# A change to a kernel

A Trainium2 kernel in Tile. Each change is traced through the code before it is run; then its result is given, and at the end why.

## The inputs

From the reference program:

~~~python
D_MODEL = 1024
BATCH = 1
SEQ = 1024
DEPTH = 1
N_MEM = 256
EPS = 1e-6
NEG_INF = -1e30
D_FF = 2816
N_HEADS_A = 8
D_QK = 64
D_V = 64
Q_LORA = 256
KV_LORA = 256
N_IDX = 4
D_IDX = 64
TOPK_MAX = 256
Q_BLOCK = 128
CONV_CH = 512
CONV_WIDTH = 31
N_HEADS_M = 4
D_HEAD_M = 128
N_BRANCH = 3
SPLITS = (Q_LORA, KV_LORA, D_IDX, N_IDX, 2 * CONV_CH, N_HEADS_M * D_HEAD_M, N_BRANCH * D_MODEL)
D_IN = sum(SPLITS)
kernel_name = "hybrid_dsa_conformer_memory_block"
_drawn_inputs = setup_inputs
def setup_inputs(seed: int = 0) -> dict:
    key = jax.random.key(seed)
    ks = iter(jax.random.split(key, 40))
    def dense(shape, fan_in):
        return jax.random.normal(next(ks), (DEPTH,) + shape, jnp.float32) * (fan_in ** -0.5)
    def gain(n):
        return 1.0 + 0.02 * jax.random.normal(next(ks), (DEPTH, n), jnp.float32)
    def bias(n):
        return 0.02 * jax.random.normal(next(ks), (DEPTH, n), jnp.float32)
    x = jax.random.normal(next(ks), (BATCH, SEQ, D_MODEL), jnp.float32)
    mem = jax.random.normal(next(ks), (BATCH, N_MEM, D_MODEL), jnp.float32)
    return {
        "x": x, "mem": mem,
        "ffn1_pre_g": gain(D_MODEL), "ffn1_post_g": gain(D_MODEL),
        "ffn1_w_gu": dense((D_MODEL, 2 * D_FF), D_MODEL), "ffn1_w_down": dense((D_FF, D_MODEL), D_FF),
        "mix_pre_g": gain(D_MODEL), "mix_post_g": gain(D_MODEL),
        "w_in": dense((D_MODEL, D_IN), D_MODEL),
        "q_norm_g": gain(Q_LORA), "kv_norm_g": gain(KV_LORA),
        "w_uq": dense((Q_LORA, N_HEADS_A * D_QK), Q_LORA),
        "w_uk": dense((KV_LORA, N_HEADS_A, D_QK), KV_LORA),
        "w_uv": dense((KV_LORA, N_HEADS_A, D_V), KV_LORA),
        "w_idx_q": dense((Q_LORA, N_IDX * D_IDX), Q_LORA),
        "idx_ln_g": gain(D_IDX), "idx_ln_b": bias(D_IDX),
        "w_dsa_o": dense((N_HEADS_A * D_V, D_MODEL), N_HEADS_A * D_V),
        "w_dw": dense((CONV_WIDTH, CONV_CH), CONV_WIDTH), "b_dw": bias(CONV_CH),
        "conv_ln_g": gain(CONV_CH), "conv_ln_b": bias(CONV_CH),
        "w_conv_out": dense((CONV_CH, D_MODEL), CONV_CH),
        "mem_norm_g": gain(D_MODEL),
        "w_mem_kv": dense((D_MODEL, 2 * N_HEADS_M * D_HEAD_M), D_MODEL),
        "w_mem_o": dense((N_HEADS_M * D_HEAD_M, D_MODEL), N_HEADS_M * D_HEAD_M),
        "w_out": dense((D_MODEL, D_MODEL), D_MODEL),
        "ffn2_pre_g": gain(D_MODEL), "ffn2_post_g": gain(D_MODEL),
        "ffn2_w_gu": dense((D_MODEL, 2 * D_FF), D_MODEL), "ffn2_w_down": dense((D_FF, D_MODEL), D_FF),
    }
def setup_inputs(seed=0):
    import zlib
    import numpy as np
    out = dict(_drawn_inputs(seed))
    spreads = {}
    factors = {'ffn1_pre_g': 2.982,
     'ffn1_post_g': 4.151,
     'mix_post_g': 11.235,
     'q_norm_g': 4.911,
     'kv_norm_g': 8.0,
     'idx_ln_g': 5.5,
     'idx_ln_b': 5.389,
     'conv_ln_g': 29.592,
     'conv_ln_b': 34.56,
     'mem_norm_g': 8.0,
     'ffn2_pre_g': 23.153,
     'ffn2_post_g': 33.824,
     'b_dw': 5.812}
    for name, (base, spread) in spreads.items():
        noise = np.random.default_rng([zlib.crc32(name.encode()), seed]).standard_normal(out[name].shape)
        drawn = base * np.exp(spread * noise) if base else spread * noise
        out[name] = __import__('jax').numpy.asarray(drawn.astype(out[name].dtype))
    for name, factor in factors.items():
        out[name] = (out[name] * factor).astype(out[name].dtype)
    return out
~~~

## The kernel

This version passes the check below.

~~~python
from collections import deque
from contextlib import ExitStack
import concourse.bass as bass
import concourse.tile as tile
from concourse import mybir
from concourse.masks import make_identity
F32 = mybir.dt.float32
F32R = mybir.dt.float32r
BF16 = mybir.dt.bfloat16
I32 = mybir.dt.int32
AF = mybir.ActivationFunctionType
OP = mybir.AluOpType
AX = mybir.AxisListType
PSUM = bass.MemoryType.PSUM
P = 128
T = 1024
D = 1024
NT = T // P
KT = D // P
FF = 2816
NF = FF // P
NMEM = 256
EPS = 1e-6
NEG = -1e30
TOPK = 256
SLOTS = 50
C_U, C_QM, C_G = 580, 1604, 2116
H_A, DH = 8, 64
TAPS = 31
FIRST = TOPK // P
FILL_E = 0.7
FILL_M = 1.7
FILL_A = (0.7, 0.7)
LATE = 3
AHEAD = 3
ON_ACT = (1, 2, 3, 5)
SEL = list(range(FIRST, NT))
class Kern:
    def __init__(self, ctx, tc, A, out):
        self.tc, self.nc, self.A, self.out = tc, tc.nc, A, out
        nc = self.nc
        self.const = ctx.enter_context(tc.tile_pool(name="const", bufs=1))
        self.small = ctx.enter_context(tc.tile_pool(name="small", bufs=4))
        self.R = ctx.enter_context(tc.tile_pool(name="blocks", bufs=1))
        ps = ctx.enter_context(tc.tile_pool(name="psum", bufs=1, space=PSUM))
        self.free_slots, self.owner, self.rings = deque(range(SLOTS)), {}, {}
        self.pt = ps.tile([P, 8, 512], F32, name="banks")
        self.ident = self.const.tile([P, P], F32, name="ident")
        make_identity(nc, self.ident)
        self.S = {}
        dram = lambda name, shape, dt=F32: tc.dram_tile(shape, dt, name=name)
        self.x1 = dram("x1_spill", [T, D])
        self.x2 = dram("x2_spill", [T, D])
        self.sig = dram("gate_spill", [3, KT, P, T])
        self.qk = dram("qk_spill", [8, 2, P, T])
        self.vs = dram("v_spill", [NT, P, 1024])
        self.qm = dram("qm_spill", [4, P, T])
        self.mkv = dram("mkv_spill", [2, P, T])
        self.br = dram("branch_spill", [4, 2, P, T])
    def blk(self, name, shape, dt=F32):
        i = self.free_slots.popleft()
        t = self.R.tile(list(shape), dt, name=name, tag=f"s{i}")
        self.owner[id(t)] = (i, t)
        return t
    def free(self, *tiles, first=False):
        for t in tiles:
            if isinstance(t, (list, tuple)):
                self.free(*t, first=first)
            elif t is not None:
                (self.free_slots.appendleft if first else self.free_slots.append)(self.owner.pop(id(t))[0])
    def ring(self, **kw):
        for name, k in kw.items():
            self.rings[name] = deque(self.free_slots.popleft() for _ in range(k))
    def drop(self, *names, first=False):
        for n in names:
            (self.free_slots.extendleft if first else self.free_slots.extend)(self.rings.pop(n))
    def rt(self, ring, name, shape, dt=F32):
        q = self.rings[ring]
        i = q.popleft()
        q.append(i)
        return self.R.tile(list(shape), dt, name=name, tag=f"s{i}")
    def sm(self, name, n, dt=F32, bufs=4):
        return self.small.tile([P, n], dt, name=name, tag=name, bufs=bufs)
    def junk(self, shape, e="a"):
        n = shape[-1] if len(shape) == 2 else shape[1] * shape[2]
        j = self.small.tile([P, 1024], BF16, name="junk" + e, tag="junk" + e, bufs=1)[:, :n]
        return j if len(shape) == 2 else j.rearrange("p (a b) -> p a b", a=shape[1])
    def banks(self, **kw):
        self.bk = {n: deque(v) for n, v in kw.items()}
    def bank(self, group):
        q = self.bk[group]
        i = q.popleft()
        q.append(i)
        return self.pt[:, i] if isinstance(i, int) else self.pt[:, i[0]:i[0] + len(i)]
    def split(self, hi, lo, raw):
        self.nc.scalar.activation(hi, raw, AF.Copy)
        self.nc.vector.tensor_sub(lo, raw, hi.bitcast(F32))
    def weight(self, name, src, shape, ring="w", raw="wr"):
        raw = self.rt(raw, name + "r", shape)
        self.nc.sync.dma_start(raw, src)
        if ring:
            hi, lo = self.rt(ring, name + "h", shape, F32R), self.rt(ring, name + "l", shape, F32R)
        else:
            hi, lo = self.blk(name + "h", shape, F32R), self.blk(name + "l", shape, F32R)
        self.split(hi, lo, raw)
        return hi, lo
    def mm3(self, out, a, b, start, stop):
        mm = self.nc.tensor.matmul
        self.first = mm(out, a[0], b[0], start=start, stop=False)
        mm(out, a[0], b[1], start=False, stop=False)
        return mm(out, a[1], b[0], start=False, stop=stop)
    def bcast(self, name, *vecs):
        t = self.blk(name, [P, 1024])
        o = 0
        for v in vecs:
            n = v.shape[0]
            self.nc.sync.dma_start(t[:, o:o + n], v[None, :].to_broadcast([P, n]))
            o += n
        return t
    def rstd(self, ss, n, name):
        nc = self.nc
        w = ss.shape[1]
        v = self.sm(name + "v", w)
        nc.vector.tensor_scalar(v, ss, 1.0 / n, EPS, op0=OP.mult, op1=OP.add)
        nc.scalar.activation(v, v, AF.Sqrt)
        r = self.sm(name + "i", w)
        nc.vector.reciprocal(r, v)
        return r
    def rms(self, x, n, name="rn"):
        ss = self.sm(name + "s", 1)
        self.nc.scalar.activation(self.junk(x.shape), x, AF.Square, accum_out=ss)
        return self.rstd(ss, n, name)
    def norm_T(self, *a):
        self.run(self.norm_then_T(*a))
    def norm_then_T(self, x, g, xh, xl, col, kk, tp_group):
        nc = self.nc
        r = self.rms(x, D)
        xn = self.rt("xt", "xn", [P, D])
        nc.vector.scalar_tensor_tensor(xn, x, r, g, op0=OP.mult, op1=OP.mult)
        self.filled = None
        yield
        for k in range(0, KT, 4):
            tp = self.bank(tp_group).rearrange("p (a b) -> p a b", a=4)
            for q in range(4):
                tr = nc.tensor.transpose(tp[:, q], xn[:, (k + q) * P:(k + q + 1) * P], self.ident)
                if k == q == 0:
                    self.behind(tr, self.filled)
            for q in range(0, 4, kk):
                b = (k + q) // kk
                self.split(xh[b][:, :, col:col + P], xl[b][:, :, col:col + P], tp[:, q:q + kk])
    def new_x(self):
        return [[self.blk("xh", [P, 2, 512], F32R) for _ in range(4)],
                [self.blk("xl", [P, 2, 512], F32R) for _ in range(4)]]
    def xs(self, X, c, k, lo=0, n=512):
        return tuple(X[c][s][k // 2][:, k % 2, lo:lo + n] for s in range(2))
    def post(self, t, y, gpost, c, resid, dest):
        nc = self.nc
        xo = self.rt("xt", "xres", [P, D])
        nc.sync.dma_start(xo, resid[t * P:(t + 1) * P])
        r = self.rms(y, D)
        t1 = y if len(y.shape) == 2 else self.rt("xt", "t1", [P, D])
        t1v = t1 if len(y.shape) == 2 else t1.rearrange("p (a b) -> p a b", a=2)
        gv = gpost if len(y.shape) == 2 else gpost.rearrange("p (a b) -> p a b", a=2)
        nc.vector.scalar_tensor_tensor(t1v, y, r, gv, op0=OP.mult, op1=OP.mult)
        nc.vector.scalar_tensor_tensor(xo, t1, c, xo, op0=OP.mult, op1=OP.add)
        nc.sync.dma_start(dest[t * P:(t + 1) * P], xo)
        return xo
    def ffn(self, X, w_gu, w_dn, done, xt):
        nc = self.nc
        self.banks(two=[(0, 1), (2, 3)], one=[4, 5, 6, 7])
        self.ring(h=4, sg=2)
        y = [self.blk("y", [P, D]) for _ in range(NT)]
        late = []
        def down(t, parts, j):
            s = slice((t % 4) * P, (t % 4 + 1) * P)
            for c in range(2):
                cs = slice(c * 512, c * 512 + 512)
                py = self.bank("one")
                for z, (hT, wd) in enumerate(parts):
                    h = hT[t // 4]
                    self.mm3(py, (h[:, 0, s], h[:, 1, s]), (wd[0][:, cs], wd[1][:, cs]), z == 0, z == len(parts) - 1)
                if j == 0:
                    nc.vector.tensor_copy(y[t][:, cs], py)
                else:
                    nc.vector.tensor_add(y[t][:, cs], py, y[t][:, cs])
        for j in range(NF):
            if j == NF - LATE:
                self.drop("h")
            w = [self.weight("w", w_gu[:, o + j * P:o + (j + 1) * P].rearrange("(k p) f -> p k f", p=P), [P, KT, P])
                 for o in (0, FF)]
            hT = []
            for c in range(2):
                pg = self.bank("two")
                for g in range(2):
                    for k in range(KT):
                        self.mm3(pg[:, g], (w[g][0][:, k], w[g][1][:, k]), self.xs(X, c, k), k == 0, k == KT - 1)
                sg = self.rt("sg", "sg", [P, 2, 512])
                nc.scalar.activation(sg[:, 0], pg[:, 0], AF.Silu)
                nc.vector.tensor_mul(sg[:, 1], pg[:, 1], sg[:, 0])
                h = self.rt("h", "h", [P, 2, 512], F32R) if j < NF - LATE else self.blk("h", [P, 2, 512], F32R)
                self.split(h[:, 0], h[:, 1], sg[:, 1])
                hT.append(h)
            wd = self.weight("wd", w_dn[j * P:(j + 1) * P], [P, D], "w" if j < NF - LATE else None)
            if j < NF - LATE:
                for t in range(NT):
                    down(t, [(hT, wd)], j)
            else:
                late.append((hT, wd))
        self.free(X, first=True)
        self.drop("sg", "w")
        self.ring(xt=xt)
        for t in range(NT):
            down(t, late, j)
            if t % 4 == 3:
                self.free([p[0][t // 4] for p in late])
            done(t, y[t])
        self.free([p[1] for p in late])
    def lat_in(self, X, t, W, per, n):
        pc = self.bank("pc")
        c, s = t // 4, (t % 4) * P
        for k in range(KT):
            w, q = W[k // per], k % per
            self.mm3(pc[:, :n], self.xs(X, c, k, s, P), (w[0][:, q], w[1][:, q]), k == 0, k == KT - 1)
        return pc
    def lat_out(self, n, t, tp):
        c, s = t // 4, (t % 4) * P
        if t % 4 == 0:
            self.S.setdefault(n, []).append((self.blk(n + "h", [P, 2, 512], F32R), self.blk(n + "l", [P, 2, 512], F32R)))
        hi, lo = self.S[n][c]
        tv = tp[:, :256].rearrange("p (a b) -> p a b", a=2)
        self.split(hi[:, :, s:s + P], lo[:, :, s:s + P], tv)
    def latents(self, X):
        nc, A, S = self.nc, self.A, self.S
        W = A["w_in"]
        w0 = [self.weight("w", W[k * P:(k + 4) * P, 0:256].rearrange("(k p) f -> p k f", p=P), [P, 4, 256], None, "wr2") for k in (0, 4)]
        gl = self.bcast("glat", A["q_norm_g"], A["kv_norm_g"])
        ln = self.const.tile([P, 2], F32, name="idxln")
        for s in range(2):
            nc.sync.dma_start(ln[s * 64:(s + 1) * 64, 0:1], A["idx_ln_g"][:, None])
            nc.sync.dma_start(ln[s * 64:(s + 1) * 64, 1:2], A["idx_ln_b"][:, None])
        S["widx"] = self.const.tile([P, NT, 4], F32, name="widx")
        self.ring(cn=2)
        for t in range(NT):
            pc = self.lat_in(X, t, w0, 4, 256)
            r = self.rms(pc[:, :256], 256, "lq")
            cn = self.rt("cn", "cn", [P, 512])
            nc.vector.scalar_tensor_tensor(cn[:, :256], pc[:, :256], r, gl[:, :256], op0=OP.mult, op1=OP.mult)
            tp = self.bank("tpc")
            for q in range(2):
                nc.tensor.transpose(tp[:, q * P:(q + 1) * P], cn[:, q * P:(q + 1) * P], self.ident)
            self.lat_out("cq", t, tp)
            yield 2.8
        self.free(w0)
        w1 = [self.weight("w", W[k * P:(k + n) * P, 256:580].rearrange("(k p) f -> p k f", p=P), [P, n, 324], None, "wr2")
              for k, n in ((0, 3), (3, 3), (6, 2))]
        S["ki"] = (self.blk("kih", [P, T], F32R), self.blk("kil", [P, T], F32R))
        for t in range(NT):
            pc = self.lat_in(X, t, w1, 3, 324)
            ki = pc[:, 256:320]
            st = self.sm("lst", 3)
            nc.scalar.activation(self.junk((P, 256)), pc[:, :256], AF.Square, accum_out=st[:, 0:1])
            nc.vector.tensor_scalar(self.junk((P, 64), "v"), ki, 1.0, None, op0=OP.mult, op1=OP.add, accum_out=st[:, 2:3])
            mu = self.sm("lmu", 2)
            nc.vector.tensor_scalar_mul(mu[:, 0:1], st[:, 2:3], -1.0 / 64)
            nc.vector.tensor_scalar_mul(mu[:, 1:2], st[:, 2:3], -2.0 / 64)
            nc.scalar.activation(self.junk((P, 64)), ki, AF.Square, bias=mu[:, 1:2], scale=2.0, accum_out=st[:, 1:2])
            r = self.rstd(st[:, 0:2], 256, "lat")
            cn = self.rt("cn", "cn", [P, 512])
            nc.vector.scalar_tensor_tensor(cn[:, :256], pc[:, :256], r[:, 0:1], gl[:, 256:512], op0=OP.mult, op1=OP.mult)
            for d in range(2):
                nc.vector.tensor_scalar(cn[:, 256 + 64 * d:320 + 64 * d], ki, mu[:, 0:1], r[:, 1:2], op0=OP.add, op1=OP.mult)
            nc.vector.tensor_scalar_mul(S["widx"][:, t], pc[:, 320:324], 1.0 / 16)
            tp = self.bank("tpc")
            for q in range(3):
                nc.tensor.transpose(tp[:, q * P:(q + 1) * P], cn[:, q * P:(q + 1) * P], self.ident)
            self.lat_out("ckv", t, tp)
            ts = slice(t * P, (t + 1) * P)
            kn = cn[:, 384:512]
            nc.vector.tensor_scalar(kn, tp[:, 256:384], ln[:, 0:1], ln[:, 1:2], op0=OP.mult, op1=OP.add)
            self.split(S["ki"][0][:, ts], S["ki"][1][:, ts], kn)
            yield 3.7
        self.free(w1, gl)
        self.drop("cn")
    def proj64(self, w, m, C, c, group):
        pq = self.bank(group)
        for k in range(2):
            self.mm3(pq, (w[0][:, k, m * P:(m + 1) * P], w[1][:, k, m * P:(m + 1) * P]),
                     (C[c][0][:, k], C[c][1][:, k]), k == 0, k == 1)
        return pq
    def index_q(self):
        nc, A, S = self.nc, self.A, self.S
        w = self.weight("wiq", A["w_idx_q"].rearrange("(k p) f -> p k f", p=P), [P, 2, 256], None, "wr2")
        qi = S["qi"] = [self.blk("qi", [P, T], F32R) for _ in range(4)]
        for c in range(2):
            for m in range(2):
                pq = self.proj64(w, m, S["cq"], c, "one")
                cs = slice(c * 512, c * 512 + 512)
                for e in range(2):
                    a, b = (slice(0, 64), slice(64, P)) if e == 0 else (slice(64, P), slice(0, 64))
                    q = qi[2 * m + e]
                    nc.scalar.activation(q[a, cs], pq[a], AF.Copy)
                    nc.vector.tensor_sub(q[b, cs], pq[a], q[a, cs].bitcast(F32))
        self.free(w)
    def scores(self):
        nc, S = self.nc, self.S
        qi = S["qi"]
        self.ring(rl=2)
        sc = S["sc"] = []
        for i in SEL:
            n = (i + 1) * P
            ng = 1 if n <= 512 else 2
            s = self.blk("sc", [P, n])
            for h in range(4):
                pl = self.bank("two")[:, :ng, :n // ng]
                for a in range(ng):
                    for z in range(2):
                        nc.tensor.matmul(pl[:, a], qi[h][:, i * P:(i + 1) * P],
                                         S["ki"][z][:, a * (n // ng):(a + 1) * (n // ng)], start=z == 0, stop=z == 1)
                rl = self.rt("rl", "rl", [P, n])
                nc.scalar.activation(rl.rearrange("p (a b) -> p a b", a=ng), pl, AF.Relu)
                wh = S["widx"][:, i, h:h + 1]
                if h == 0:
                    nc.vector.tensor_scalar_mul(s, rl, wh)
                else:
                    nc.vector.scalar_tensor_tensor(s, rl, wh, s, op0=OP.mult, op1=OP.add)
            self.causal(s[:, i * P:])
            sc.append(s)
            yield 2.6
        self.drop("rl")
        self.free(qi, S["ki"])
    def causal(self, d):
        self.nc.gpsimd.affine_select(out=d, in_=d, compare_op=OP.is_ge, fill=NEG, base=0, pattern=[[-1, P]], channel_multiplier=1)
    def topk(self):
        nc, S = self.nc, self.S
        V = nc.vector
        sc = S["sc"]
        ns = [(i + 1) * P for i in SEL]
        m = len(SEL)
        on_act = set(ON_ACT)
        cst = lambda name, dt=F32, w=m: self.const.tile([P, w], dt, name="tk_" + name)
        order = [q for q in range(m) if q not in on_act] + sorted(on_act)
        nv = m - len(on_act)
        col = {q: z for z, q in enumerate(order)}
        ka, kb, nn = cst("ka"), cst("kb"), cst("nn")
        for q, n in enumerate(ns):
            z = col[q]
            V.memset(ka[:, z:z + 1], float(n - TOPK + 1))
            V.memset(kb[:, z:z + 1], float(2 * TOPK - 1 - n))
            V.memset(nn[:, z:z + 1], float(n))
        cnt, kth, goal, sg, ge, gi = cst("cnt"), cst("kth"), cst("goal"), cst("sg"), cst("ge"), cst("gi", I32)
        thr, cand, neg, zero = cst("thr"), cst("cand"), cst("neg"), cst("zero")
        def count(q, thr_ap, op):
            V.tensor_scalar(self.junk((P, ns[q]), "v"), sc[q], thr_ap, None, op0=op, op1=OP.add, accum_out=cnt[:, col[q]:col[q] + 1])
        def signs(q, bias, scale):
            z = col[q]
            nc.scalar.activation(self.junk((P, ns[q])), sc[q], AF.Sign, bias=bias[:, z:z + 1], scale=scale, accum_out=cnt[:, z:z + 1])
        V.memset(zero, 0.0)
        for q in range(m):
            signs(q, zero, 1.0)
        V.tensor_add(cnt, cnt, nn)
        V.tensor_scalar(ge, cnt, 2.0 * TOPK, None, op0=OP.is_ge)
        V.tensor_scalar(sg, ge, 2.0, -1.0, op0=OP.mult, op1=OP.add)
        V.tensor_mul(kth, ge, kb)
        V.tensor_add(kth, kth, ka)
        V.tensor_copy(goal[:, :nv], kth[:, :nv])
        V.scalar_tensor_tensor(goal[:, nv:], kth[:, nv:], 2.0, nn[:, nv:], op0=OP.mult, op1=OP.subtract)
        for q in order[:nv]:
            V.tensor_scalar_mul(sc[q], sc[q], sg[:, col[q]:col[q] + 1])
        V.memset(thr, 0.0)
        ti, ci, ni = thr.bitcast(I32), cand.bitcast(I32), neg.bitcast(I32)
        for b in range(30, -1, -1):
            V.tensor_scalar(ni[:, nv:], ti[:, nv:], (1 << b) - (1 << 31), None, op0=OP.bitwise_or)
            V.tensor_scalar(ci[:, :nv], ti[:, :nv], 1 << b, None, op0=OP.bitwise_or)
            for q in order:
                if q in on_act:
                    signs(q, neg, sg[:, col[q]:col[q] + 1])
                else:
                    count(q, cand[:, col[q]:col[q] + 1], OP.is_ge)
            V.tensor_tensor(gi, cnt, goal, op=OP.is_ge)
            V.scalar_tensor_tensor(ti, gi, b, ti, op0=OP.logical_shift_left, op1=OP.bitwise_or)
        lo, hi, cy = cst("lo", I32), cst("hi", I32), cst("cy", I32)
        V.tensor_scalar(lo, ti, 0xFFFF, None, op0=OP.bitwise_and)
        V.tensor_scalar(lo, lo, 1, None, op0=OP.add)
        V.tensor_scalar(hi, ti, 16, None, op0=OP.logical_shift_right)
        V.tensor_scalar(cy, lo, 16, None, op0=OP.logical_shift_right)
        V.tensor_tensor(hi, hi, cy, op=OP.add)
        V.tensor_scalar(lo, lo, 0xFFFF, None, op0=OP.bitwise_and)
        V.scalar_tensor_tensor(ci, hi, 16, lo, op0=OP.logical_shift_left, op1=OP.bitwise_or)
        for q in order:
            V.tensor_scalar_mul(sc[q], sc[q], sg[:, col[q]:col[q] + 1])
        for q in order[nv:]:
            count(q, cand[:, col[q]:col[q] + 1], OP.is_ge)
            V.tensor_scalar_mul(sc[q], sc[q], sg[:, col[q]:col[q] + 1])
        V.tensor_tensor(gi[:, nv:], cnt[:, nv:], kth[:, nv:], op=OP.is_ge)
        V.copy_predicated(thr[:, nv:], gi[:, nv:], cand[:, nv:])
        V.tensor_mul(thr, thr, sg)
        V.tensor_scalar_mul(neg, thr, -1.0)
        room = cst("room")
        mask = S["mask"]
        self.ring(tk=2)
        for q in order:
            n = ns[q]
            i, z = SEL[q], col[q]
            t, c, r = (x[:, z:z + 1] for x in (thr, cnt, room))
            signs(q, neg, 1.0)
            e = self.rt("tk", "eq", [P, 2, 1024], BF16)
            eq, sl = e[:, 0, :n], e[:, 1, :n]
            V.tensor_scalar(eq, sc[q], t, None, op0=OP.is_equal)
            pre = self.rt("tk", "pre", [P, n])
            V.tensor_tensor_scan(pre, eq, eq, 0.0, op0=OP.add, op1=OP.bypass)
            V.tensor_sub(r, pre[:, n - 1:], c)
            V.tensor_scalar(r, r, 0.5, TOPK - 0.5 * n, op0=OP.mult, op1=OP.add)
            V.scalar_tensor_tensor(eq, pre, r, eq, op0=OP.is_le, op1=OP.mult)
            V.scalar_tensor_tensor(sl, sc[q], t, eq, op0=OP.is_gt, op1=OP.add)
            V.tensor_scalar(mask[i], sl, -1.0, -NEG, op0=OP.add, op1=OP.mult)
            self.causal(mask[i][:, i * P:])
        self.drop("tk")
        self.free(sc)
    def masks(self):
        nc, S = self.nc, self.S
        packs = S["packs"] = [self.blk("mask", [P, 2048], BF16) for _ in range(3)]
        S["mask"] = [packs[q][:, o:o + (i + 1) * P] for i, (q, o) in enumerate(
            [(0, 0), (0, 128), (0, 384), (0, 768), (0, 1280), (1, 0), (1, 768), (2, 0)])]
        for i in range(FIRST):
            nc.gpsimd.memset(S["mask"][i], 0.0)
            self.causal(S["mask"][i][:, i * P:])
    def proj_w(self, col):
        return self.weight("w", self.A["w_in"][:, col:col + P].rearrange("(k p) f -> p k f", p=P), [P, KT, P])
    def proj(self, X, w, c):
        pp = self.bank("fl")
        for k in range(KT):
            self.filled = self.mm3(pp, (w[0][:, k], w[1][:, k]), self.xs(X, c, k), k == 0, k == KT - 1)
        return pp
    def stored(self, X, col, dest, fn):
        nc = self.nc
        w = self.proj_w(col)
        s = self.rt("st", "st", [P, 2, 512])
        yield
        for c in range(2):
            nc.scalar.activation(s[:, c], self.proj(X, w, c), fn)
            if c == 0:
                yield
        nc.sync.dma_start(dest, s.rearrange("p a b -> p (a b)"))
    def run(self, gen):
        for _ in gen:
            pass
    def gate(self, X, b, f):
        self.run(self.stored(X, C_G + b * D + f * P, self.sig[b, f], AF.Sigmoid))
    def mem_q(self, X, h):
        return self.stored(X, C_QM + h * P, self.qm[h], AF.Copy)
    def glu(self, X, m):
        nc = self.nc
        s = self.rt("st", "sgu", [P, 2, 512])
        t = self.blk("u", [P, T])
        w = self.proj_w(C_U + 512 + m * P)
        for c in range(2):
            nc.scalar.activation(s[:, c], self.proj(X, w, c), AF.Sigmoid)
        w = self.proj_w(C_U + m * P)
        for c in range(2):
            nc.vector.tensor_mul(t[:, c * 512:c * 512 + 512], self.proj(X, w, c), s[:, c])
        return t
    def conv_consts(self):
        nc, A = self.nc, self.A
        raw = self.blk("taps", [P, 512])
        nc.sync.dma_start(raw[:TAPS], A["w_dw"])
        for q, n in enumerate(("b_dw", "conv_ln_g", "conv_ln_b")):
            nc.sync.dma_start(raw[TAPS + q:TAPS + q + 1], A[n][None, :])
        self.cc = self.const.tile([P, 4, TAPS + 3], F32, name="convc")
        tp = self.pt[:, 7].rearrange("p (a b) -> p a b", a=4)
        for m in range(4):
            nc.tensor.transpose(tp[:, m, :TAPS + 3], raw[:TAPS + 3, m * P:(m + 1) * P], self.ident[:TAPS + 3, :TAPS + 3])
        nc.vector.tensor_copy(self.cc, tp[:, :, :TAPS + 3])
        self.free(raw)
    def conv(self, m, u):
        nc = self.nc
        a = self.blk("acc", [P, T])
        nc.vector.tensor_scalar(a, u, self.cc[:, m, TAPS - 1:TAPS], self.cc[:, m, TAPS:TAPS + 1], op0=OP.mult, op1=OP.add)
        for j in range(TAPS - 2, -1, -1):
            s = TAPS - 1 - j
            nc.vector.scalar_tensor_tensor(a[:, s:], u[:, :T - s], self.cc[:, m, j:j + 1], a[:, s:], op0=OP.mult, op1=OP.add)
        self.free(u, first=True)
        return a
    def conv_norm(self, acc):
        nc = self.nc
        yt = [self.blk("yt", [P, 2, 512]) for _ in range(4)]
        st = self.const.tile([P, 3, NT], F32, name="cnst")
        y = lambda t: yt[t // 2][:, t % 2]
        for t in range(NT):
            tp = self.bank("cn")
            for m in range(4):
                nc.tensor.transpose(tp[:, m * P:(m + 1) * P], acc[m][:, t * P:(t + 1) * P], self.ident)
            nc.vector.tensor_scalar(y(t), tp, 1.0, None, op0=OP.mult, op1=OP.add, accum_out=st[:, 0, t:t + 1])
            nc.vector.tensor_scalar_mul(st[:, 1, t:t + 1], st[:, 0, t:t + 1], -1.0 / 512)
            nc.scalar.activation(self.junk((P, 512)), y(t), AF.Square, bias=st[:, 1, t:t + 1], accum_out=st[:, 2, t:t + 1])
        self.free(acc)
        r = self.rstd(st[:, 2], 512, "cn")
        yield
        cb = [(self.blk("cbh", [P, T], F32R), self.blk("cbl", [P, T], F32R)) for _ in range(4)]
        for c in range(2):
            for t in range(4 * c, 4 * c + 4):
                nc.vector.tensor_scalar(y(t), y(t), st[:, 1, t:t + 1], r[:, t:t + 1], op0=OP.add, op1=OP.mult)
            for m in range(4):
                tq = self.bank("cn")
                for t in range(4):
                    nc.tensor.transpose(tq[:, t * P:(t + 1) * P], y(4 * c + t)[:, m * P:(m + 1) * P], self.ident)
                z = self.rt("wr", "z", [P, 512])
                nc.scalar.activation(z, tq, AF.Silu, scale=self.cc[:, m, TAPS + 1:TAPS + 2], bias=self.cc[:, m, TAPS + 2:TAPS + 3])
                cs = slice(c * 512, c * 512 + 512)
                self.split(cb[m][0][:, cs], cb[m][1][:, cs], z)
        self.free(yt)
        yield cb
    def mem_kv(self):
        nc, A, S = self.nc, self.A, self.S
        xs = []
        for t in range(NMEM // P):
            x = self.rt("xt", "mx", [P, D])
            nc.sync.dma_start(x, A["mem"][t * P:(t + 1) * P])
            xs.append(x)
            if t == 0:
                g = self.bcast("gm", A["mem_norm_g"])
        mh = [self.blk("mh", [P, 4, NMEM], F32R) for _ in range(2)]
        ml = [self.blk("ml", [P, 4, NMEM], F32R) for _ in range(2)]
        for t in range(NMEM // P):
            self.norm_T(xs[t], g, mh, ml, t * P, 4, "tp")
        m = lambda k, lo=0, n=NMEM: (mh[k // 4][:, k % 4, lo:lo + n], ml[k // 4][:, k % 4, lo:lo + n])
        W = A["w_mem_kv"]
        o = self.blk("mk", [P, 4, NMEM])
        for h in range(4):
            w = self.weight("w", W[:, h * P:(h + 1) * P].rearrange("(k p) f -> p k f", p=P), [P, KT, P])
            pk = self.bank("fl")[:, :NMEM]
            for k in range(KT):
                self.mm3(pk, (w[0][:, k], w[1][:, k]), m(k), k == 0, k == KT - 1)
            nc.scalar.activation(o[:, h], pk, AF.Copy)
        nc.sync.dma_start(self.mkv[0], o.rearrange("p a b -> p (a b)"))
        v = self.blk("mv", [P, 2, 512])
        pv = [self.bank("fl"), self.bank("fl")]
        for k2 in range(KT // 2):
            w = self.weight("w", W[k2 * 256:(k2 + 1) * 256, 512:].rearrange("(k p) f -> p k f", p=P), [P, 2, 512])
            for t in range(2):
                for q in range(2):
                    k = k2 * 2 + q
                    self.mm3(pv[t], m(k, t * P, P), (w[0][:, q], w[1][:, q]), k == 0, k == KT - 1)
        for t in range(2):
            nc.scalar.activation(v[:, t], pv[t], AF.Copy)
        nc.sync.dma_start(self.mkv[1], v.rearrange("p a b -> p (a b)"))
        self.free(mh, ml, g, o, v)
    def mem_attn(self):
        nc, S = self.nc, self.S
        K = self.weight("mk", self.mkv[0].rearrange("p (a b) -> p a b", a=4), [P, 4, NMEM], None, "wr2")
        V = self.weight("mv", self.mkv[1].rearrange("p (a b) -> p a b", a=2), [P, 2, 512], None, "wr2")
        sc = 128 ** -0.5
        self.ring(mq=2, pm=2, pT=2, st2=1)
        self.filled = None
        def scores(h, c):
            raw = self.rt("wr2", "qmr", [P, 512])
            nc.sync.dma_start(raw, self.qm[h, :, c * 512:c * 512 + 512])
            q = self.rt("mq", "mq", [P, 2, 512], F32R)
            self.split(q[:, 0], q[:, 1], raw)
            p = self.rt("pm", "pm", [P, 4, NMEM])
            sm = self.sm("msm", 4)
            mx = self.sm("mmx", 4)
            for t2 in range(2):
                ps = self.bank("ms").rearrange("p (a b) -> p a b", a=2)
                for e in range(2):
                    ts = slice((2 * t2 + e) * P, (2 * t2 + e + 1) * P)
                    self.mm3(ps[:, e], (q[:, 0, ts], q[:, 1, ts]), (K[0][:, h], K[1][:, h]), True, True)
                es = slice(2 * t2, 2 * t2 + 2)
                nc.vector.reduce_max(mx[:, es], ps, axis=AX.X)
                nc.vector.tensor_scalar_mul(mx[:, es], mx[:, es], -sc)
                for e in range(2):
                    t = 2 * t2 + e
                    nc.scalar.activation(p[:, t], ps[:, e], AF.Exp, bias=mx[:, t:t + 1], scale=sc, accum_out=sm[:, t:t + 1])
            nc.vector.reciprocal(sm, sm)
            for t in range(4):
                nc.gpsimd.tensor_scalar(p[:, t], p[:, t], sm[:, t:t + 1], 1.0, op0=OP.mult, op1=OP.mult)
            return h, c, p
        def values(h, c, p):
            hs = slice(h * P, (h + 1) * P)
            po = self.bank("mo")
            pTs = []
            for mt in range(2):
                tp = self.bank("mt")
                for t in range(4):
                    tr = nc.tensor.transpose(tp[:, t * P:(t + 1) * P], p[:, t, mt * P:(mt + 1) * P], self.ident)
                    if mt == t == 0:
                        self.behind(tr, self.filled)
                pT = self.rt("pT", "pT", [P, 2, 512], F32R)
                self.split(pT[:, 0], pT[:, 1], tp)
                pTs.append(pT)
            yield 1.0
            for mt in range(2):
                mm = self.mm3(po, (V[0][:, mt, hs], V[1][:, mt, hs]), (pTs[mt][:, 0], pTs[mt][:, 1]), mt == 0, mt == 1)
                if mt == 0:
                    self.behind(self.first, self.filled)
            o = self.rt("st2", "ost", [P, 2, 512], F32R)
            self.split(o[:, 0], o[:, 1], po)
            for r in range(2):
                nc.sync.dma_start(self.br[h, r, :, c * 512:c * 512 + 512], o[:, r].bitcast(F32))
        prev = None
        for h in range(4):
            for c in range(2):
                cur = scores(h, c)
                yield 1.2
                if prev:
                    yield from values(*prev)
                    yield 1.3
                prev = cur
        yield from values(*prev)
        yield 1.3
        self.drop("mq", "pm", "pT", "st2")
        self.free(K, V)
    def qkv(self):
        nc, A, S = self.nc, self.A, self.S
        w = self.weight("wuv", A["w_uv"].rearrange("(k p) h d -> p k (h d)", p=P), [P, 2, 512], None, "wr2")
        self.ring(st2=2)
        for t in range(NT):
            s = self.rt("st2", "vst", [P, H_A, 2, DH], F32R)
            c, ts = t // 4, slice((t % 4) * P, (t % 4 + 1) * P)
            C = S["ckv"][c]
            pv = self.bank("one")
            for k in range(2):
                self.mm3(pv, (C[0][:, k, ts], C[1][:, k, ts]), (w[0][:, k], w[1][:, k]), k == 0, k == 1)
            self.split(s[:, :, 0], s[:, :, 1], pv.rearrange("p (h d) -> p h d", d=DH))
            nc.sync.dma_start(self.vs[t], s.rearrange("p h a d -> p (h a d)").bitcast(F32))
            yield 1.3
        for z, (n, pat, src) in enumerate((("w_uq", "(k p) f -> p k f", "cq"), ("w_uk", "(k p) h d -> p k (h d)", "ckv"))):
            self.free(w)
            w = self.weight("wu", A[n].rearrange(pat, p=P), [P, 2, 512], None, "wr2")
            for m in range(4):
                for c in range(2):
                    s = self.rt("st2", "qst", [P, 2, 512], F32R)
                    self.split(s[:, 0], s[:, 1], self.proj64(w, m, S[src], c, "one"))
                    for r in range(2):
                        nc.sync.dma_start(self.qk[4 * z + m, r, :, c * 512:c * 512 + 512], s[:, r].bitcast(F32))
                yield 2.6
        self.free(w, S["cq"], S["ckv"])
        self.drop("st2")
    def load_v(self, grp, c):
        nc = self.nc
        V = []
        for t2 in range(2 * c + 2):
            v = self.blk("v", [P, 8, P], F32R)
            nc.sync.dma_start(v.bitcast(F32).rearrange("p (t h) d -> p t (h d)", t=2),
                              self.vs[2 * t2:2 * t2 + 2, :, grp * 512:grp * 512 + 512].rearrange("t p c -> p t c"))
            V.append(v)
        return V
    def load_stack(self, dst, row, e, lo, hi):
        self.nc.sync.dma_start(dst.bitcast(F32), self.qk[row, :, e * 64:e * 64 + 64, lo:hi])
    def behind(self, ins, *before):
        for b in before:
            if b is not None:
                self.tc.add_manual_dep(ins.ins, b.ins.name, mybir.DependencyInfo(
                    mybir.DependencyClass.NoSync, mybir.DependencyReason.DATA), reason="order")
    def attn(self):
        nc, S = self.nc, self.S
        O = S["O"]
        prev = V = None
        self.filled = None
        for c in range(2):
            if c:
                self.banks(s=[(0, 1)], tp=[2, 3, 4], po=[5], fl=[6, 7])
            for h in range(H_A):
                e = h % 2
                if e == 0:
                    O.append(self.blk("O", [P, 2, 512], F32R))
                K = self.rt("qk", "K", [P, (4 * c + 4) * P], F32R)
                Q = self.rt("qk", "Q", [P, 2, 512], F32R)
                self.load_stack(K, 4 + h // 2, e, 0, (4 * c + 4) * P)
                self.load_stack(Q[:, 0], h // 2, e, c * 512, c * 512 + 512)
                for r in range(2):
                    nc.sync.dma_start(Q[r * 64:r * 64 + 64, 1].bitcast(F32),
                                      self.qk[h // 2, 1 - r, e * 64:e * 64 + 64, c * 512:c * 512 + 512])
                for g in range(2):
                    i0 = 4 * c + 2 * g
                    p, qk = self.weights_of(Q, K, i0)
                    yield (0.2 * i0 + 0.3) * FILL_A[i0 // 4]
                    if prev:
                        yield from self.weigh(*prev, qk)
                    if h % 4 == 0 and g == 0:
                        if V:
                            self.free(V)
                        V = self.load_v(h // 4, c)
                    prev = (h, g, i0, p, V, O[-1])
        yield from self.weigh(*prev, None)
        self.free(V)
    def weights_of(self, Q, K, i0):
        nc = self.nc
        sc = DH ** -0.5
        pair = []
        for i in (i0, i0 + 1):
            n = (i + 1) * P
            ng = 1 if n <= 512 else 2
            n2 = n // ng
            ps = self.bank("s")
            ps = (ps[:, None] if len(ps.shape) == 2 else ps)[:, :ng, :n2]
            for a in range(ng):
                for z in range(2):
                    mm = nc.tensor.matmul(ps[:, a], Q[:, z, i % 4 * P:(i % 4 + 1) * P], K[:, a * n2:(a + 1) * n2],
                                          start=z == 0, stop=z == 1)
            p = self.rt("p", "p", [P, n])
            mx = self.sm("amx", 1)
            nc.vector.tensor_tensor_reduce(out=p.rearrange("p (a b) -> p a b", a=ng), in0=ps,
                                           in1=self.S["mask"][i].rearrange("p (a b) -> p a b", a=ng), scale=-sc, scalar=3e38,
                                           op0=OP.add, op1=OP.min, accum_out=mx)
            sm = self.sm("asm", 1)
            nc.scalar.activation(p, p, AF.Exp, bias=mx, scale=-1.0, accum_out=sm)
            nc.vector.reciprocal(sm, sm)
            nc.vector.tensor_scalar_mul(p, p, sm)
            pair.append(p)
        return pair, mm
    def weigh(self, h, g, i0, pair, V, ob, qk):
        nc = self.nc
        if g == 0:
            self.po = self.bank("po")
        po = self.po
        todo = deque()
        first = True
        def values():
            nonlocal first
            pT, n, k2 = todo.popleft()
            for d in range(2):
                kt = 2 * k2 + d
                w = min(256, n - 256 * d)
                for z in (1, 0):
                    mm = nc.tensor.matmul(po[:, g * 256 + 256 - w:g * 256 + 256], V[k2][:, d * 4 + h % 4], pT[:, z, 256 * d:256 * d + w],
                                          start=kt == 0 and z == 1, stop=kt == i0 + 1 and z == 0)
                    if first:
                        self.behind(mm, self.filled)
                        first = False
        nb = i0 // 2 + 1
        for k2 in range(nb):
            tp = self.bank("tp")
            tiles = [(kt, r) for kt in (2 * k2, 2 * k2 + 1) for r in range(2) if kt <= i0 + r]
            for q, (kt, r) in enumerate(tiles):
                tr = nc.tensor.transpose(tp[:, q * P:(q + 1) * P], pair[r][:, kt * P:(kt + 1) * P], self.ident)
                if k2 == 0 and q == 0:
                    self.behind(tr, self.filled)
            n = len(tiles) * P
            pT = self.rt("pT", "pT", [P, 2, 512], F32R)
            self.split(pT[:, 0, :n], pT[:, 1, :n], tp[:, :n])
            todo.append((pT, n, k2))
            if k2 == min(nb, 3) - 1:
                yield 0.8 * min(nb, 3) * FILL_A[i0 // 4]
            if k2 >= 2:
                values()
        while todo:
            values()
        if g == 1:
            a = slice(h % 2 * 64, h % 2 * 64 + 64)
            o = self.rt("pT", "osum", [P, 2, 512])
            nc.scalar.activation(o[a, 0], po[64:], AF.Copy)
            nc.vector.tensor_add(o[a, 1], po[:64], o[a, 0])
            self.split(ob[a, 0], ob[a, 1], o[a, 1])
        yield 0.7 * nb * FILL_A[i0 // 4]
    def branch(self, get, w, b, halves=(0, 1), last=None, group="fl"):
        nc, part = self.nc, self.S["part"]
        lo, nh = halves[0] * 512, len(halves) * 512
        first = not part
        for f2 in range(KT // 2):
            wt = self.weight("wo", w[:, f2 * 256:(f2 + 1) * 256].rearrange("(k p) f -> p k f", p=P), [P, 4, 256])
            for q in range(2):
                f = 2 * f2 + q
                s = self.rt("st", "sigr", [P, nh])
                nc.sync.dma_start(s, self.sig[b, f, :, lo:lo + nh])
                if first:
                    part.append(self.blk("part", [P, T]))
                for c in halves:
                    py = self.bank(group)
                    cs = slice(c * 512 - lo, c * 512 - lo + 512)
                    pr = part[f][:, c * 512:c * 512 + 512]
                    for k in range(4):
                        self.filled = self.mm3(py, (wt[0][:, k, q * P:(q + 1) * P], wt[1][:, k, q * P:(q + 1) * P]), get(k, c), k == 0, k == 3)
                        if k == 1:
                            yield 1.3
                    nc.vector.tensor_mul(pr if first else s[:, cs], py, s[:, cs])
                    if last:
                        nc.gpsimd.tensor_add(s[:, cs], s[:, cs], pr)
                        mb = self.blk("mg", [P, 2, 512], F32R)
                        self.split(mb[:, 0], mb[:, 1], s[:, cs])
                        last[c].append(mb)
                    elif not first:
                        nc.gpsimd.tensor_add(pr, s[:, cs], pr)
                    if c != halves[-1]:
                        yield 1.3
                yield 1.3
    def mix(self, lead, fill, ratio):
        done = want = 0.0
        for cost in lead:
            want += cost * ratio
            while done < want:
                n = next(fill, None)
                if n is None:
                    break
                done += n
    def build(self):
        nc, A, S = self.nc, self.A, self.S
        warm = self.const.tile([P, 1], F32, name="warm")
        nc.vector.memset(warm, 1.0)
        nc.scalar.activation(warm, warm, AF.Sqrt)
        self.ring(wr=3, xt=6, w=9)
        self.banks(tp=[4, 5, 6, 7], fl=[0, 1, 2, 3])
        self.mem_kv()
        X = [self.new_x(), self.new_x()]
        g = None
        for t in range(NT):
            x = self.rt("xt", "x", [P, D])
            nc.sync.dma_start(x, A["x"][t * P:(t + 1) * P])
            g = g or self.bcast("gpre", A["ffn1_pre_g"])
            c = t // 4
            self.norm_T(x, g, X[c][0], X[c][1], (t % 4) * P, 2, "tp")
        self.free(g)
        self.drop("xt")
        G = {}
        X2 = [None, None]
        def head(t, y):
            if t == 0:
                G["post"] = self.bcast("gpost", A["ffn1_post_g"])
                G["pre"] = self.bcast("gpre", A["mix_pre_g"])
                self.banks(one=[4, 5], tp=[0, 1, 2, 3], fl=[6, 7])
                self.ring(w=2 * AHEAD, st=AHEAD)
                G["ahead"] = [self.mem_q(X2, h) for h in range(AHEAD)]
                for q in G["ahead"]:
                    next(q)
            c = t // 4
            if t % 4 == 0:
                X2[c] = self.new_x()
            x1 = self.post(t, y, G["post"], 0.5, A["x"], self.x1)
            self.free(y)
            self.norm_T(x1, G["pre"], X2[c][0], X2[c][1], (t % 4) * P, 2, "tp")
            if t == NT - 1:
                for q in G["ahead"]:
                    next(q)
        self.ffn(X, A["ffn1_w_gu"], A["ffn1_w_down"], head, 4)
        X = X2
        self.free(G["post"], G["pre"])
        self.drop("xt")
        for q in G["ahead"]:
            self.run(q)
        self.drop("w", "st")
        self.ring(w=4, st=2, acc=1, wr2=2)
        self.conv_consts()
        u, ends = [], []
        def early():
            yield from self.latents(X)
            self.index_q()
            yield 5.2
            yield from self.qkv()
            yield from self.scores()
        def heavy():
            for m in range(4):
                u.append(self.glu(X, m))
                yield 20.8
            for h in range(AHEAD, 4):
                self.run(self.mem_q(X, h))
                yield 10.4
            todo = [(b, f) for b in (0, 2, 1) for f in range(KT)]
            for b, f in todo[:-4]:
                self.gate(X, b, f)
                yield 10.4
            ends.extend(self.stored(X, C_G + b * D + f * P, self.sig[b, f], AF.Sigmoid) for b, f in todo[-4:])
            for e in ends[:2]:
                next(e)
            yield 0.0
        fill = heavy()
        self.banks(pc=[0, 1, 2], tpc=[3, 4], fl=[5, 6, 7], two=[(0, 1), (2, 3)], one=[3, 4])
        self.mix(early(), fill, FILL_E)
        self.banks(fl=[5, 6, 7], ms=[0, 1], mt=[2, 3], mo=[4])
        self.mix(self.mem_attn(), fill, FILL_M)
        self.drop("wr2")
        self.banks(fl=[4, 5, 6, 7])
        for _ in fill:
            pass
        self.masks()
        self.topk()
        self.drop("acc", first=True)
        acc = [self.conv(m, u[m]) for m in range(4)]
        self.banks(cn=[0, 1, 2, 3], fl=[4, 5, 6, 7])
        cn = self.conv_norm(acc)
        self.ring(qk=4)
        next(cn)
        for e in ends[:-2]:
            self.run(e)
        for _ in range(2):
            for e in ends[-2:]:
                next(e)
        self.free(X[0])
        cb = next(cn)
        self.ring(p=4, pT=3)
        for e in ends[-2:]:
            self.run(e)
        self.drop("w", "st", "wr")
        self.free(X[1])
        self.ring(wr=2, w=4, st=2)
        self.banks(s=[0, 1], tp=[2, 3, 4], po=[5], fl=[6, 7])
        M = [[], []]
        O = S["O"] = []
        S["part"] = []
        y_a = lambda c, group: self.branch(lambda k, c: (O[4 * c + k][:, 0], O[4 * c + k][:, 1]), A["w_dsa_o"], 0, (c,), M, group)
        def outputs():
            half = lambda B: lambda k, c: tuple(x[:, c * 512:c * 512 + 512] for x in B[k])
            yield from self.branch(half(cb), A["w_conv_out"], 1)
            self.free(*cb)
            om = [tuple(self.blk("om", [P, T], F32R) for _ in range(2)) for _ in range(4)]
            for h in range(4):
                for r in range(2):
                    nc.sync.dma_start(om[h][r].bitcast(F32), self.br[h, r])
            yield from self.branch(half(om), A["w_mem_o"], 2)
            self.free(*om)
            yield from y_a(0, "fl")
            self.free(O[:4])
        fill = outputs()
        self.mix(self.attn(), fill, 1.0)
        for _ in fill:
            pass
        self.drop("qk", "p", "pT", "wr", "st", "w")
        self.ring(wr=3, w=6, st=3)
        self.free(S["packs"])
        self.banks(two=[(0, 1), (2, 3)], tp=[4, 5, 6, 7], one=[4, 5, 6, 7])
        for _ in y_a(1, "one"):
            pass
        self.free(O[4:], S["part"])
        self.drop("w", "st")
        wo = [self.weight("wout", A["w_out"][k * P:(k + 1) * P], [P, D], None) for k in range(KT)]
        gpost = self.bcast("gpost", A["mix_post_g"])
        g = self.bcast("gpre", A["ffn2_pre_g"])
        self.ring(xt=4)
        X = [self.new_x(), None]
        nt = None
        for t in range(NT):
            c, s = t // 4, slice((t % 4) * P, (t % 4 + 1) * P)
            if t == 4:
                self.free(M[0])
                X[1] = self.new_x()
            py = self.bank("two")
            for k in range(KT):
                for n in range(2):
                    mb = M[c][k]
                    cs = slice(n * 512, n * 512 + 512)
                    self.filled = self.mm3(py[:, n], (mb[:, 0, s], mb[:, 1, s]), (wo[k][0][:, cs], wo[k][1][:, cs]), k == 0, k == KT - 1)
            if nt:
                self.run(nt)
            x2 = self.post(t, py, gpost, 1.0, self.x1, self.x2)
            nt = self.norm_then_T(x2, g, X[c][0], X[c][1], (t % 4) * P, 2, "tp")
            next(nt)
        self.run(nt)
        self.free(M[1], wo, g, gpost)
        self.drop("xt")
        self.ring(w=9)
        def tail(t, y):
            if t == 0:
                G["post"] = self.bcast("gpost", A["ffn2_post_g"])
            self.post(t, y, G["post"], 0.5, self.x2, self.out)
        self.ffn(X, A["ffn2_w_gu"], A["ffn2_w_down"], tail, 6)
_SHAPES = {
    "x": (T, D), "mem": (NMEM, D), "ffn1_pre_g": (D,), "ffn1_post_g": (D,), "ffn1_w_gu": (D, 2 * FF), "ffn1_w_down": (FF, D),
    "mix_pre_g": (D,), "mix_post_g": (D,), "w_in": (D, 5188), "q_norm_g": (256,), "kv_norm_g": (256,), "w_uq": (256, 512),
    "w_uk": (256, 8, 64), "w_uv": (256, 8, 64), "w_idx_q": (256, 256), "idx_ln_g": (64,), "idx_ln_b": (64,), "w_dsa_o": (512, D),
    "w_dw": (TAPS, 512), "b_dw": (512,), "conv_ln_g": (512,), "conv_ln_b": (512,), "w_conv_out": (512, D), "mem_norm_g": (D,),
    "w_mem_kv": (D, D), "w_mem_o": (512, D), "w_out": (D, D), "ffn2_pre_g": (D,), "ffn2_post_g": (D,), "ffn2_w_gu": (D, 2 * FF),
    "ffn2_w_down": (FF, D),
}
def emit(tc, A, out):
    with ExitStack() as ctx:
        Kern(ctx, tc, A, out).build()
def kernel(**inputs):
    import numpy as _np
    import concourse.bacc as _bacc
    from concourse.bass_utils import run_bass_kernel_spmd as _run
    nc = _bacc.Bacc("TRN2", target_bir_lowering=False, num_devices=1)
    arrays, A = {}, {}
    for name, shape in _SHAPES.items():
        a = _np.ascontiguousarray(_np.asarray(inputs[name]).reshape(shape))
        arrays[f"in_{name}"] = a
        A[name] = nc.dram_tensor(f"in_{name}", shape, F32, kind="ExternalInput").ap()
    out = nc.dram_tensor("out_0", (T, D), F32, kind="ExternalOutput").ap()
    with tile.TileContext(nc) as tc:
        emit(tc, A, out)
    r = _run(nc, [arrays], core_ids=[0])
    return r.results[0]["out_0"].reshape(1, T, D)
~~~

## The check

Each version is built for the chip and then run in the instruction-level simulator with its race detector on. The run must end, and the outputs must be finite and agree with the reference within bounds. A version can fail by a data race, a semaphore race, a deadlock, NaN or inf, wrong values, a read of memory that it has not written, or a refusal by the build. The simulator fills memory that was never written with NaN and refuses most reads of bytes that still belong to an earlier tile. Tile gives a tile its slot at its first write; tiles of one tag take their slots in the order in which the code first writes them, while other ready work may be reordered; a deadlock over slots is found when the kernel is built.

## Change 1, to the kernel above

~~~diff
--- before.py
+++ after.py
@@ -7,6 +7,7 @@
 F32 = mybir.dt.float32
 F32R = mybir.dt.float32r
 BF16 = mybir.dt.bfloat16
+F16 = mybir.dt.float16
 I32 = mybir.dt.int32
 AF = mybir.ActivationFunctionType
 OP = mybir.AluOpType
@@ -640,12 +641,12 @@
         V = []
         for t2 in range(2 * c + 2):
             v = self.blk("v", [P, 8, P], F32R)
-            nc.sync.dma_start(v.bitcast(F32).rearrange("p (t h) d -> p t (h d)", t=2),
+            nc.gpsimd.dma_start(v.bitcast(F32).rearrange("p (t h) d -> p t (h d)", t=2),
                               self.vs[2 * t2:2 * t2 + 2, :, grp * 512:grp * 512 + 512].rearrange("t p c -> p t c"))
             V.append(v)
         return V
     def load_stack(self, dst, row, e, lo, hi):
-        self.nc.sync.dma_start(dst.bitcast(F32), self.qk[row, :, e * 64:e * 64 + 64, lo:hi])
+        self.nc.gpsimd.dma_start(dst.bitcast(F32), self.qk[row, :, e * 64:e * 64 + 64, lo:hi])
     def behind(self, ins, *before):
         for b in before:
             if b is not None:
@@ -668,7 +669,7 @@
                 self.load_stack(K, 4 + h // 2, e, 0, (4 * c + 4) * P)
                 self.load_stack(Q[:, 0], h // 2, e, c * 512, c * 512 + 512)
                 for r in range(2):
-                    nc.sync.dma_start(Q[r * 64:r * 64 + 64, 1].bitcast(F32),
+                    nc.gpsimd.dma_start(Q[r * 64:r * 64 + 64, 1].bitcast(F32),
                                       self.qk[h // 2, 1 - r, e * 64:e * 64 + 64, c * 512:c * 512 + 512])
                 for g in range(2):
                     i0 = 4 * c + 2 * g
@@ -783,6 +784,15 @@
                     if c != halves[-1]:
                         yield 1.3
                 yield 1.3
+    def warm_up(self):
+        nc = self.nc
+        a, b = (self.const.tile([P, 512], F16, name=n) for n in ("warma", "warmb"))
+        nc.vector.memset(a, 0.5)
+        nc.vector.memset(b, 0.25)
+        for i in range(12):
+            nc.tensor.matmul(self.pt[:, 6], (a, b)[i % 2][:, :P], b, start=True, stop=True)
+        for i in range(12):
+            nc.tensor.matmul(self.pt[:, 7, :256], (a, b)[i % 2][:, :P], b[:, :256], start=True, stop=True)
     def mix(self, lead, fill, ratio):
         done = want = 0.0
         for cost in lead:
@@ -799,6 +809,7 @@
         nc.scalar.activation(warm, warm, AF.Sqrt)
         self.ring(wr=3, xt=6, w=9)
         self.banks(tp=[4, 5, 6, 7], fl=[0, 1, 2, 3])
+        self.warm_up()
         self.mem_kv()
         X = [self.new_x(), self.new_x()]
         g = None
~~~

### Trace

1. The diff, hunk by hunk.
- `F16 = mybir.dt.float16` is a new name.
- `load_v`: the load of `v` blocks from `self.vs` moves from `nc.sync` to `nc.gpsimd`. It touches DRAM `v_spill` and the block slots.
- `load_stack` and the two-trip `for r` loop in `attn`: the loads of `K`, `Q[:, 0]` and `Q[.., 1]` from `self.qk` move to `nc.gpsimd`. They touch ring `qk`.
- `warm_up` is new: two `[P, 512]` F16 tiles in pool `const`, names `warma` and `warmb`, two VectorE memsets, 12 matmuls into bank 6 (512 columns) and 12 into bank 7 (256 columns).
- `build` calls `self.warm_up()` after `self.banks(...)` and before `self.mem_kv()`.

2. Does the DMA of `load_v` stay legal on the GpSimd queue? The destination is `v.bitcast(F32)` and `self.vs` is F32, so there is no cast. Its last dimension is a run of 512 floats on each side. For c=0, t2 runs 0..1; for c=1 it runs 0..3. Destination `[P, 2, 512]` matches source `[P, 2, 512]`. The steps after dim 0 stay within a partition. A plain copy from this queue is legal.

3. `load_stack`: `K` at c=0 is `[P, 512]` and the source is 2 x 64 x 512; at c=1 the width is 1024. `Q[:, 0]` is 128 x 512. The trips r=0 and r=1 write `Q[0:64, 1]` and `Q[64:128, 1]` from rows 1 and 0 of the hi/lo pair. Element counts and dtypes are what they were, and only the issuing engine differs.

4. Could a GpSimd load read `qk_spill` or `v_spill` before the stores of `qkv` land? The stores are still on `nc.sync`. Two queues have no order of their own, but both spills are `tc.dram_tile` objects, whose accesses Tile tracks; it emits a wait on the store's completion for the read on the other queue. The same tracking covers the reuse of ring `qk`: a slot's next tile waits for the release of the old one. Within GpSimd the loads sit among `tensor_add` calls from `branch`; these are waits on traced producers issued in scheduler order, so no cycle forms from the change of engine alone.

5. `warm_up` operands. Stationary `(a, b)[i % 2][:, :P]` is `[128, 128]` F16 and moving `b` is `[128, 512]` F16, both two-byte types. Output `self.pt[:, 6]` is `[128, 512]` F32, 2048 bytes, exactly one bank; `self.pt[:, 7, :256]` is 1024 bytes in bank 7. Trip 0 uses `a`, trip 1 `b`, trip 11 `b`. Both tiles are fully written by the memsets before any read, and Tile orders VectorE before TensorE.

6. Do the warm matmuls disturb banks 6 and 7? In `mem_kv` the group `tp=[4, 5, 6, 7]` sends fp32 transposes there: with t=0, k=0 and k=4 take banks 4 and 5; t=1 takes 6 and 7. The writes are all on TensorE, whose matmuls complete in program order, and the readers come after the transposes through traced waits. Each later accumulation opens with `start=True`, which clears the bits over the bank, so no warm value is added. 128 x 0.5 x 0.25 = 16 is finite in any case. This access is ordered.

7. Do `warma` and `warmb` share a slot in a `bufs=1` pool? Neither has an explicit tag. `cst` in `topk` makes 17 const tiles through one lambda, told apart only by `name=`. A shared tag there would leave `ka` and `kb` fighting over one slot. So the name gives the tag, and these are two separate slots of 512 x 2 = 1024 bytes each.

8. Does SBUF hold 2048 more bytes per partition? The room is 224 - 16, about 208 KiB, as the Trainium skill gives in "SBUF — State Buffer" (it writes the usable part as approximately 208).
- `blocks`: `SLOTS = 50`. Is each slot full size? Rings `wr=3, xt=6, w=9` take 18; `gm`, two `mh`, two `ml`, `mk` and `mv` take 7, making 25; `new_x` twice takes 16, making 41; `gpre` makes 42; eight `y` blocks reach 50, since freed slots go to the back of the deque. Each of these is 1024 floats, 4096 bytes. Total 50 x 4096 = 204800.
- `junka` and `junkv`: `[P, 1024]` BF16 each, 2 x 2048 = 4096. Running sum 208896.
- `const` before the change: ident 512, idxln 8, widx 128, convc 4 x 34 x 4 = 544, cnst 96, warm 4, and the `tk_` tiles 17 x 24 = 408. Sum 1700. Running sum 210596.
- `small`, four buffers each: `rns`, `rnv`, `rni`, `lqs`, `lqv`, `lqi` 6 x 16 = 96; `lst` 48; `lmu` 32; `latv`, `lati` 64; `cnv`, `cni` 256; `msm`, `mmx` 128; `amx`, `asm` 32. Sum 656. Running sum 211252.

9. The unpadded sum before the change is 211252, leaving about 1,500 bytes. Adding 2048 gives 213300, which is about 500 over. If each slot is rounded up to 32 bytes, const becomes 512 + 32 + 128 + 544 + 96 + 32 + 544 = 1888, and the 16 small names become 16 x 4 x 32 = 2048. That makes 208896 + 3936 = 212832, only just within the limit. This agrees with the previous version building, and with the warm tiles it becomes 214880, which is about 2,000 over.

10. Can anything give the space back? All of `const`, `small`, `blocks` are entered on the same `ExitStack` in `__init__` and stay open until `build` ends. `warma` and `warmb` have their own tags, so the area is not handed to `blocks` after the warm-up. `SLOTS` is untouched and so are the junk tiles. The change removes nothing in exchange.

11. Weighing. The moved DMAs are legal and ordered by tracking. The warm matmuls are legal and ordered on TensorE. The space total exceeds the partition under both ways of rounding, on every schedule, and is met while the kernel is built, before any instruction runs. The remaining doubt is the exact size of the usable area, whose figure is stated as approximate. The forecast is that allocation fails for lack of SBUF.

Verdict before the run: the build refuses it (chance of passing: 8 in 100).

### Result

The version was refused by the build.

~~~text
ValueError: Not enough space for pool "blocks" with 200 kb per partition, max_allocated=0 in MemoryType.SB. There was 198 kb per partition left
  Pool allocated at kernel.py:45
  line 988, in kernel: emit(tc, A, out)
  line 974, in emit: with ExitStack() as ctx:
~~~

## Trying a fix

Steps 8 to 10 found it. `blocks` asks for 200 kb, which is 50 slots of 4096 bytes, and 198 kb was left once `warma` and `warmb` enlarged `const` by 2048 bytes. The warm operands need storage that already exists, so one borrowed block slot serves.

~~~diff
--- before.py
+++ after.py
@@ -787,5 +787,6 @@
     def warm_up(self):
         nc = self.nc
-        a, b = (self.const.tile([P, 512], F16, name=n) for n in ("warma", "warmb"))
+        w = self.blk("warmab", [P, 2, 512], F16)
+        a, b = w[:, 0], w[:, 1]
         nc.vector.memset(a, 0.5)
         nc.vector.memset(b, 0.25)
@@ -794,4 +795,5 @@
         for i in range(12):
             nc.tensor.matmul(self.pt[:, 7, :256], (a, b)[i % 2][:, :P], b[:, :256], start=True, stop=True)
+        self.free(w, first=True)
     def mix(self, lead, fill, ratio):
         done = want = 0.0
~~~

The pair takes 2048 bytes of one 4096-byte slot, so `const` returns to its old size and 50 slots fit again. `first=True` restores the deque exactly, leaving every later slot choice unchanged; `gm` takes the slot after the warm matmuls' last reads. The remaining risk is a fault that the refusal hid, in the loads moved to `nc.gpsimd` or in the F16 matmuls; both look legal and tracked. Chance of passing: 88 in 100.

The patched version passed the check.

The run confirms that the build now fits and that the moved loads and F16 matmuls pass the check; the patched version was not run on a chip. The patch cures the fault for the check. It keeps the whole change and adds no wait beyond slot reuse, but gives up free overlap of the `gm` load with the warm matmuls. A plain `self.free(w)` would put the slot at the back of the deque instead.

## Why change 1 failed

The rule is one of space: pools open at the same time must together fit what a partition offers, which the Trainium skill's "SBUF — State Buffer" puts at about 208 KiB on trn2. Before the change, the total padded as in step 9 left next to nothing. A tile with a tag of its own in pool `const` keeps its bytes reserved until `build` ends, whereas a block slot is already paid for and can be handed on.

On a chip. The build refuses this version, so no program exists and nothing reaches a chip.

The trace in hindsight. The forecast was right, and step 9 decided it with the padded sum.

Step 8 has one false detail: "eight `y` blocks reach 50". `ffn` first runs `self.ring(h=4, sg=2)`, so after slot 42 those rings take 43 to 48 and the first two `y` blocks take 49 and 50. All are 4096 bytes, so 204800 stands.

The 32-byte rounding and the exact usable size were assumptions; the message fits them, and it fits step 7's separate slots. The moved GpSimd loads and the warm matmuls of steps 2 to 6 remain in the patched version, so the check accepts them together. No second fault showed.

To carry over. When a change adds tiles under new tags, or enlarges a tag, in a pool that is open together with others, add up every open pool in padded bytes against the partition. If the sum is too large, check whether a short-lived tile can borrow a slot that is already counted.
